# A change to a kernel

A Trainium2 kernel in Tile. Each change is traced through the code before it is run; then its result is given, and at the end why.

## The inputs

From the reference program:

~~~python
D_MODEL = 1024
BATCH = 1
SEQ = 512
DEPTH = 2
HEAD_DIM = 64
MIX_WIDTH = D_MODEL
ATT_Q_HEADS = (MIX_WIDTH // 2) // HEAD_DIM
ATT_KV_HEADS = 2
ATT_GROUP = ATT_Q_HEADS // ATT_KV_HEADS
ATT_WIDTH = ATT_Q_HEADS * HEAD_DIM
ATT_KV_WIDTH = ATT_KV_HEADS * HEAD_DIM
WINDOW = 128
BLOCK = 128
RWKV_HEADS = (MIX_WIDTH // 4) // HEAD_DIM
RWKV_WIDTH = RWKV_HEADS * HEAD_DIM
DECAY_LORA = 64
ICLR_LORA = 64
GATE_LORA = 128
RWKV_GN_EPS = 64e-5
CONV_WIDTH = MIX_WIDTH - ATT_WIDTH - RWKV_WIDTH
CONV_K = 3
ATT_PROJ_WIDTH = ATT_WIDTH + 2 * ATT_KV_WIDTH
RWKV_SIZES = (RWKV_WIDTH, RWKV_WIDTH, RWKV_WIDTH, DECAY_LORA, ICLR_LORA, GATE_LORA)
RWKV_PROJ_WIDTH = 3 * RWKV_WIDTH + DECAY_LORA + ICLR_LORA + GATE_LORA
CONV_PROJ_WIDTH = 3 * CONV_WIDTH
PROJ_WIDTH = ATT_PROJ_WIDTH + RWKV_PROJ_WIDTH + CONV_PROJ_WIDTH
D_FF = 2816
N_MOD = 9
EPS = 1e-6
DEPTH_2 = 1
DSA_PATTERNS = ((128, 1), (512, 4), (2048, 16))
DSA_GROUPS = 3
DSA_HEADS = 8
DSA_HEAD_DIM = 64
DSA_BLOCK = 128
def setup_inputs(seed=0):
    out = dict(first_inputs(seed))
    for name, value in second_inputs(seed + 1).items():
        if name != "x":
            out[name + "_2"] = value
    return out
def setup_inputs(seed=0):
    import zlib
    import numpy as np
    out = dict(_drawn_inputs(seed))
    spreads = {}
    factors = {'att_q_gain': 6.126,
     'att_k_gain': 6.606,
     'att_sinks': 3.67,
     'rwkv_w_w2': 8.0,
     'rwkv_a0': 3.192,
     'rwkv_a_w2': 3.246,
     'rwkv_gn_w': 3.021,
     'rwkv_gn_b': 8.0,
     'gdn_norm_w_2': 6.229,
     'w_up_a_2': 2.825}
    for name, (base, spread) in spreads.items():
        noise = np.random.default_rng([zlib.crc32(name.encode()), seed]).standard_normal(out[name].shape)
        drawn = base * np.exp(spread * noise) if base else spread * noise
        out[name] = jnp.asarray(drawn.astype(out[name].dtype))
    for name, factor in factors.items():
        out[name] = (out[name] * factor).astype(out[name].dtype)
    return out
~~~

## The kernel

This version passes the check below. Parts that the changes do not touch are left out, as marked.

~~~python
from contextlib import ExitStack
import numpy as np
import concourse.bass as bass
import concourse.tile as tile
from concourse import mybir
F32 = mybir.dt.float32
F32R = mybir.dt.float32r
ACT = mybir.ActivationFunctionType
ALU = mybir.AluOpType
PSUM = bass.MemoryType.PSUM
MUL, ADD, SUB, MAX, MIN = ALU.mult, ALU.add, ALU.subtract, ALU.max, ALU.min
D = 1024
T = 512
FF_PARTS = ((0, 8), (8, 7), (15, 7))
NEG = -1.0e30
DECAY_SCALE = float(np.exp(-0.5))
_PRM = {}
_n = 0
for _name, _w in (
    [
        (f"{v}{l}", w)
        for l in range(2)
# ... lines 23 to 30 left out
    _PRM[_name] = (_n, _w)
    _n += _w
NPRM = _n
_CST = {}
_n = 0
for _name, _w in (
    ("ones", 128), ("cols", 4), ("bones", 128), ("ident", 128), ("m_att", 256), ("m_gram", 128), ("m_16", 64),
    ("m_32", 64), ("eye16", 256), ("seg", 512), ("m_dsa", 256), ("m_d4", 128), ("m_d16", 128), ("eye64", 64),
    ("sel", 512), ("n_gram", 128),
):
    _CST[_name] = (_n, _w)
    _n += _w
NCST = _n
NCST1 = _CST["m_dsa"][0]
def _constants():
    f = np.float32
    o = {}
    p = np.arange(128)
    o["ident"] = np.eye(128)
    o["ones"] = np.ones((128, 128))
    o["bones"] = (p[:, None] // 64 == p[None, :] // 64)
    q, k = p[:, None], p[None, :]
    prev_a, cur = np.where(k > q, 0, NEG), np.where(k <= q, 0, NEG)
    o["m_att"] = np.concatenate([prev_a, cur], 1)
    o["m_dsa"] = np.concatenate([np.where(k >= q, 0, NEG), cur], 1)
    o["m_d4"] = cur
    o["m_d16"] = np.where((k <= q) & (k % 4 == q % 4), 0, NEG)
    s, t = (p % 64)[:, None], np.arange(64)[None, :]
    o["m_gram"] = np.concatenate([s < t, s <= t], 1)
    sb, tb = s // 16, t // 16
    o["n_gram"] = np.where(o["m_gram"], 0, NEG)
# ... lines 62 to 64 left out
    o["eye16"] = np.tile(np.eye(16).reshape(1, 256), (128, 1))
    o["seg"] = np.tile((np.arange(512) % 64 != 0)[None], (128, 1))
    sel = np.zeros((128, 4, 128))
# ... lines 68 to 76 left out
    o["cols"] = np.tile(np.array([[10 * np.log(2.0), 1.0, 0.0, 0.0]]), (128, 1))
    rope = np.stack([np.tile(cos.T, (2, 1)), np.tile(sin.T, (2, 1))], 1)
    return np.concatenate([np.asarray(o[n], f).reshape(128, w) for n, (_, w) in _CST.items()], 1), rope
def _fm(v):
    return np.ascontiguousarray(np.asarray(v).reshape(-1, 128).T)
def _blocks(w):
    k, f = w.shape
    return w.reshape(k // 128, 128, f // 128, 128).transpose(2, 1, 0, 3)
def _layout(i):
# ... lines 86 to 90 left out
    for l in range(2):
        for n in ("b_ada", "g_ffn1", "g_mix", "g_ffn2"):
            prm[f"{n}{l}"] = _fm(a[n][l])
        prm[f"qg{l}"] = np.tile(a["att_q_gain"][l], 2)[:, None]
        prm[f"kg{l}"] = np.tile(a["att_k_gain"][l], 2)[:, None]
        prm[f"sink{l}"] = np.tile(a["att_sinks"][l][None], (128, 1))
# ... lines 97 to 107 left out
    prm["gnw"] = np.tile(a["gdn_norm_w_2"][0], 2)[:, None]
# ... lines 109 to 119 left out
    att, rw, cv = np.arange(768), 768 + np.arange(1024), 1792 + np.arange(768)
    cols = np.concatenate([rw, 512 + np.arange(128), qperm, 640 + np.arange(128),
                           cv[256:384], cv[512:640], cv[384:512], cv[640:768], cv[0:256]])
    d["mix_in"] = np.stack([_blocks(a["w_mix_in"][l][:, cols]) for l in range(2)])
    rows = np.concatenate([qperm, 768 + np.arange(256)])
    d["mix_oa"] = np.stack([_blocks(a["w_mix_out"][l][rows]) for l in range(2)])
# ... lines 126 to 134 left out
    d["in_z"] = np.concatenate([_blocks(w[:, 4608:5120]), _blocks(w[:, 6656:7168])])
    d["in_gate"] = np.stack([_blocks(w[:, 7184:8208]), _blocks(w[:, 8208:9232])])
    d["up"] = np.stack([_blocks(a["w_up_a_2"][0]), _blocks(a["w_up_b_2"][0])], 2)
    d["out2"] = _blocks(a["w_out_2"][0])
    return {n: np.ascontiguousarray(v) for n, v in d.items()}
class _Arena:
    home = {}
    def __init__(self, pool=None, n=0, shape=None, dt=None, name=""):
        self.free_ = []
        self.own(*[pool.tile(shape, dt, tag=f"{name}{i}", name=f"{name}{i}") for i in range(n)])
    def own(self, *tiles):
        for t in tiles:
            _Arena.home[id(t)] = self
        self.free_.extend(tiles)
    def some(self, n):
        a = _Arena()
        a.own(*[self.get() for _ in range(n)])
        return a
    def get(self):
        return self.free_.pop(0)
    @staticmethod
    def put(*tiles):
        for t in tiles:
            _Arena.home[id(t)].free_.append(t)
class _Stream:
    def __init__(self, gen):
        self.gen, self.value, self.owed = gen, None, 0.0
    def _step(self):
        try:
            return next(self.gen)
        except StopIteration as e:
            self.gen, self.value = None, e.value
    def pieces(self, us):
        self.owed += us
        while self.gen and self.owed > 0:
            c = self._step()
            if c is None:
                self.owed = 0.0
                break
            self.owed -= c
            yield c
    def push(self, gen):
        old = self.gen
        def both():
            yield from gen
            return (yield from old) if old else None
        self.gen = both()
    def take(self, us):
        for _ in self.pieces(us):
            pass
    def until(self, done):
        while not done():
            assert self._step() is not None or done()
    def rest(self):
        while self.gen:
            c = self._step()
            assert c is not None or not self.gen
            yield c or 0.0
    def finish(self):
        for _ in self.rest():
            pass
        return self.value
def _c8(x):
    return x.rearrange("p (c s) -> p c s", s=64)
def _flat(x):
    return x.rearrange("p a b -> p (a b)")
class _Net:
    def __init__(self, ctx, tc, io):
        self.tc, self.nc, self.io = tc, tc.nc, io
        e = ctx.enter_context
        self.cp = e(tc.tile_pool(name="const", bufs=1))
        gp = e(tc.tile_pool(name="fixed", bufs=1))
        self.res = [gp.tile([128, T], F32, tag=f"res{k}", name=f"res{k}") for k in range(8)]
        self.H = _Arena(gp, 16, [128, T], F32R, "hn")
        self.G = _Arena(gp, 8, [128, T], F32, "g")
        self.S = _Arena(gp, 16, [128, 64], F32, "sm")
        self.wp = e(tc.tile_pool(name="w", bufs=WBUF))
        self.pd = e(tc.tile_pool(name="pd", bufs=2, space=PSUM))
        self.pr = e(tc.tile_pool(name="pr", bufs=3, space=PSUM))
        self.pa = e(tc.tile_pool(name="pa", bufs=2, space=PSUM))
        self.px = e(tc.tile_pool(name="px", bufs=1, space=PSUM))
        self.dp = e(tc.tile_pool(name="scratch", bufs=1, space=bass.MemoryType.DRAM))
        nc = self.nc
        self.prm = self.cp.tile([128, NPRM], F32, name="prm")
        self.cst = self.cp.tile([128, NCST1], F32, name="cst")
        nc.sync.dma_start(self.prm, io["prm"])
        n0 = _CST["bones"][0]
        nc.sync.dma_start(self.cst[:, :n0], io["cst"][:, :n0])
        self.ahead, self.primed, self.fill, self.behind = [], [], _Stream(None), False
        self.mod = [self.cp.tile([128, 72], F32, name=f"mod{l}") for l in range(2)]
    def P(self, name, j=None, n=1):
        o, w = _PRM[name]
        return self.prm[:, o:o + w] if j is None else self.prm[:, o + j:o + j + n]
    def C(self, name):
        o, w = _CST[name]
        return self.cst[:, o:o + w] if o < NCST1 else self.cst2[:, o - NCST1:o - NCST1 + w]
    def psum(self, kind):
        pool = {"d": self.pd, "r": self.pr, "a": self.pa, "x": self.px}[kind]
        return pool.tile([128, T], F32, tag=kind, name=f"p{kind}")
    def tt(self, o, a, b, op, eng=None):
        (eng or self.nc.vector).tensor_tensor(o, a, b, op=op)
    def ts(self, o, a, s0, s1, op0, op1=None, eng=None):
        e = eng or self.nc.vector
        if op1 is None:
            e.tensor_scalar(o, a, s0, None, op0=op0)
        else:
            e.tensor_scalar(o, a, s0, s1, op0=op0, op1=op1)
    def stt(self, o, a, s, b, op0, op1):
        self.nc.vector.scalar_tensor_tensor(o, a, s, b, op0=op0, op1=op1)
    def act(self, o, a, f, **kw):
        self.nc.scalar.activation(o, a, f, **kw)
    def mm(self, o, a, b, start=True, stop=True):
        ins = self.nc.tensor.matmul(o, a, b, start=start, stop=stop)
        if self.behind:
            self.behind = False
            self.pin(ins)
    def take(self, us):
        if us > 0 and self.fill.gen:
            self.behind = False
            self.fill.take(us)
            self.behind = PIN
    def split(self, x, A, eng=None, scale=1.0):
        h, l = A.get(), A.get()
        self.act(h, x, ACT.Copy, scale=scale)
        if scale == 1.0:
            self.tt(l, x, h.bitcast(F32), SUB, eng)
        else:
            self.stt(l, x, scale, h.bitcast(F32), MUL, SUB)
        return h, l
    def load(self, src, n, now=False, into=None):
        nc = self.nc
        if self.ahead and not now:
            return self.ahead.pop(0)
        raw = self.wp.tile([128, 1024], F32, tag="raw", name="raw", bufs=4)
        nc.sync.dma_start(raw[:, :n], src)
        if into:
            wh, wl = into
        else:
            wh = self.wp.tile([128, 1024], F32R, tag="wh", name="wh")
            wl = self.wp.tile([128, 1024], F32R, tag="wl", name="wl")
        nc.scalar.activation(wh[:, :n], raw[:, :n], ACT.Copy)
        nc.gpsimd.tensor_tensor(wl[:, :n], raw[:, :n], wh[:, :n].bitcast(F32), op=SUB)
        return wh, wl
    def mm3_(self, ps, w, xs, off=0, first=True, last=True):
        wh, wl = w
        n = len(xs)
        for k, (xh, xl) in enumerate(xs):
            c = slice(off + k * 128, off + k * 128 + 128)
            self.mm(ps, wh[:, c], xh, first and k == 0, False)
            self.mm(ps, wl[:, c], xh, False, False)
            self.mm(ps, wh[:, c], xl, False, last and k == n - 1)
            yield 0.65
    def mm3(self, *a, **kw):
        _Stream(self.mm3_(*a, **kw)).finish()
    def block_(self, src, xs, kind="d"):
        if self.primed:
            return self.primed.pop(0)
        w = self.load(_flat(src), len(xs) * 128)
        ps = self.psum(kind)
        yield from self.mm3_(ps, w, xs)
        return ps
    def block(self, *a, **kw):
        return _Stream(self.block_(*a, **kw)).finish()
    def log_exp(self):
        self.tables = self.nc.scalar.preload_act_table_set("natural_log_exp_and_others")
        self.pin(self.tables)
    def pin(self, ins):
        self.tc.keep_in_program_order(ins)
    def rsqrt(self, ss, scale, eps, A, floor=False, late=False, cols=slice(None)):
        tiles = A.get(), A.get(), A.get()
        v, y, u = (z[:, cols] for z in tiles)
        ss = ss[:, cols]
        ins = self.nc.vector.tensor_scalar(v, ss, scale, eps, op0=MUL, op1=MAX if floor else ADD)
        if late:
            self.pin(ins)
        with self.tc.issue_after(self.tables.ins):
            if floor:
                self.act(y, v, ACT.Ln, scale=float(2 ** 20))
                self.act(y, y, ACT.Exp, scale=-0.5, bias=self.C("cols")[:, 0:1])
            else:
                self.act(y, v, ACT.Ln)
                self.act(y, y, ACT.Exp, scale=-0.5)
        self.tt(u, y, v, MUL)
        self.tt(u, u, y, MUL)
        self.ts(u, u, -0.5, 1.5, MUL, ADD)
        self.tt(y, y, u, MUL)
        A.put(tiles[0], tiles[2])
        return tiles[1]
    def sums(self):
        nc, G = self.nc, self.G
        acc = None
        ps = self.psum("x")
# ... lines 327 to 342 left out
        nc, G, res = self.nc, self.G, self.res
        hv = (slice(0, T // 2), slice(T // 2, T))
        acc, sq = G.get(), G.get()
# ... lines 346 to 355 left out
        def piece(n, h):
            f, c = order[n], hv[h]
            last[f](h, c)
            if n == 0 and not done:
                return self.act(acc[:, c], res[f][:, c], ACT.Square)
            z = G.get()
            self.act(z[:, c], res[f][:, c], ACT.Square)
            if n == len(order) - 1:
                kept[h] = z
            else:
                self.tt(acc[:, c], acc[:, c], z[:, c], ADD)
                G.put(z)
        def total(h):
            ps = self.psum("xa"[h])
            self.mm(ps[:, hv[h]], self.C("ones"), acc[:, hv[h]], True, False)
            self.mm(ps[:, hv[h]], self.C("ones"), kept[h][:, hv[h]], False, True)
            G.put(kept[h])
            return self.rsqrt(ps, 1.0 / D, 1e-6, G, cols=hv[h])
# ... lines 374 to 376 left out
        n0 = max(1, len(order) // 3)
# ... lines 378 to 395 left out
        ps = [self.psum(kind) for _, kind in blocks]
# ... lines 397 to 422 left out
    def drop(self, pairs):
        for h, l in pairs:
            self.H.put(h, l)
    def ada(self, l, b, late=False):
        raw = self.early.tile([128, D], F32, tag="ada", name="ada", bufs=self.nada)
        self.nc.sync.dma_start(raw, self.io["w_ada"][l, b])
        ins = self.nc.vector.tensor_tensor_reduce(raw, raw, self.ca, 1.0, self.P(f"b_ada{l}", b), MUL, ADD, self.mod[l][:, b:b + 1])
        if late:
            self.pin(ins)
    def modulation(self, l, i, gname):
        g = self.cp.tile([128, 8], F32, name=f"gain{l}{i}")
        m = self.mod[l]
        self.stt(g, m[:, 24 * i + 8:24 * i + 16], 1.0, self.P(f"{gname}{l}"), ADD, MUL)
        return g, m[:, 24 * i:24 * i + 8]
    def gate(self, l, i, half):
        s = self.cp.tile([128, 8], F32, name=f"gate{l}{i}")
        self.ts(s, self.mod[l][:, 24 * i + 16:24 * i + 24], 1.0, half, ADD, MUL)
        return s
    def add_res(self, f, ps, s):
        self.stt(self.res[f], ps, s[:, f:f + 1], self.res[f], MUL, ADD)
    def ffn(self, l, n, hn, i, fill, turn):
        with self.tc.tile_pool(name=f"{n}{l}", bufs=1, reuse_waits="tile") as pool:
            A = _Arena(pool, 16, [128, T], F32R, "act")
            F = _Arena(pool, 4, [128, T], F32, "f")
# ... lines 447 to 473 left out
            for f in range(end, 8):
                w = [pool.tile([128, m * 128], F32R, name=f"last{f}{x}") for x in "hl"]
                last[f] = self.later(f, self.load(_flat(self.io[f"{n}_out{p}"][l, f]), m * 128, into=w), acts, s, "dr"[f % 2])
            return turn(last, list(range(end)))
    def later(self, f, w, xs, s, kind, off=0):
        def do(h, c):
            ps = self.psum(kind)
            self.mm3(ps[:, c], w, [(xh[:, c], xl[:, c]) for xh, xl in xs], off=off)
            if s is None:
                self.tt(self.res[f][:, c], self.res[f][:, c], ps[:, c], ADD)
            else:
                self.stt(self.res[f][:, c], ps[:, c], s[:, f:f + 1], self.res[f][:, c], MUL, ADD)
        return do
    def _diag(self, d):
        return bass.AP(d.tensor, d.offset, [[1040, 128], [64, 16], [1, 16]])
    def _full(self, d, u, h):
        return bass.AP(d.tensor, d.offset + (2 * u + h) * 33280, [[64, 64], [4160, 8], [1, 64]])
    def zero_scratch(self):
# ... lines 492 to 495 left out
        for i in range(2):
            for n in range(3):
                d = self.dp.tile([4 * 33280], F32, tag=f"scr{i}{n}", name=f"scr{i}{n}")
                if n:
                    for r in range(2):
                        nc.sync.dma_start(d[r * 65536:(r + 1) * 65536].rearrange("(p f) -> p f", p=128), z)
                    nc.sync.dma_start(d[131072:133120].rearrange("(p f) -> p f", p=128), z[:, :16])
                self.scr.append(d)
        self.G.put(z)
        n0 = _CST["bones"][0]
        nc.sync.dma_start(self.cst[:, n0:], self.io["cst"][:, n0:NCST1])
    def invert(self, ns, A, which, mix):
        nc = self.nc
        inv, lev = (INV, LEV) if mix else (INV2, LEV2)
        dn, dx, dxt = self.scr[3 * which:3 * which + 3]
        b3 = lambda z: z[:, :256].rearrange("p (i j) -> p i j", i=16)
        tl, tx, tm = A.get(), A.get(), A.get()
        lb, x, xt = b3(tl), b3(tx), tx[:, 256:512].rearrange("p (i j) -> p i j", i=16)
        hv = (slice(0, 64), slice(64, 128))
        for u in range(2):
            for h in range(2):
                nc.scalar.dma_start(self._full(dn, u, h), _c8(ns[u])[hv[h]])
        nc.scalar.dma_start(lb, self._diag(dn))
        nc.vector.tensor_copy(x, b3(self.C("eye16")))
        self.take(inv[0])
        for j in range(15):
            n, m = 15 - j, j + 1
            t3 = tm[:, :n * m].rearrange("p (i c) -> p i c", i=n)
            self.tt(t3, lb[:, j, j + 1:16].unsqueeze(2).to_broadcast([128, n, m]),
                    x[:, j, 0:m].unsqueeze(1).to_broadcast([128, n, m]), MUL)
            self.tt(x[:, j + 1:16, 0:m], x[:, j + 1:16, 0:m], t3, SUB)
            self.take(inv[1])
        nc.vector.tensor_copy(xt, x.rearrange("p i j -> p j i"))
        A.put(tl, tm)
        X, XT = [], []
        for src, scr, dst in ((x, dx, X), (xt, dxt, XT)):
            nc.scalar.dma_start(self._diag(scr), src)
            for u in range(2):
                f = A.get()
                for h in range(2):
                    nc.scalar.dma_start(_c8(f)[hv[h]], self._full(scr, u, h))
                dst.append(f)
        A.put(tx)
        self.take(inv[2])
        bm = lambda m: self.C(m).unsqueeze(1).to_broadcast([128, 8, 64])
        for n, mask in enumerate(("m_16", "m_32")):
            for u in range(2):
                if n == 0:
                    nm = A.get()
                    self.tt(_c8(nm), _c8(ns[u]), bm(mask), MUL, nc.gpsimd)
                else:
                    nm = ns[u]
                    self.tt(_c8(nm), _c8(nm), bm(mask), MUL, nc.gpsimd)
                z = A.get()
                nc.scalar.copy(z, self.quad8(nm, X[u]))
                A.put(nm)
                self.take(lev)
                if n == 0:
                    ps = self.quad8(XT[u], z)
                    self.tt(X[u], X[u], ps, SUB)
                    self.take(lev)
                ps = self.quad8(z, XT[u])
                self.tt(XT[u], XT[u], ps, SUB)
                A.put(z)
                self.take(lev)
        A.put(*X)
        return XT
    def quad8(self, a, b):
        ps = self.psum("r")
        p, a, b = _c8(ps), _c8(a), _c8(b)
        for c in range(8):
            for h in (slice(0, 64), slice(64, 128)):
                self.mm(p[h, c], a[h, c], b[h, c])
        return ps
    def trans8(self, a, kind="r"):
        ident = self.C("ident")
        ps = self.psum(kind)
        p, a = _c8(ps), _c8(a)
        for c in range(8):
            self.mm(p[64:128, c], a[64:128, c], ident[64:128, 64:128])
            self.nc.tensor.transpose(p[0:64, c], a[0:64, c], ident[0:64, 0:64])
        return ps
    def rwkv(self, l, hn, A):
        nc = self.nc
        one = self.cp.tile([128, 16], F32, name=f"rw{l}")
# ... lines 581 to 607 left out
        gd = mixed[7]
        gm = self.C("m_gram").rearrange("p (x s) -> p x s", x=2)
        hv = (slice(0, 64), slice(64, 128))
        take = self.take
        pairs = []
        for b in range(2):
            R, K, V = mixed[b], mixed[2 + b], mixed[4 + b]
# ... lines 615 to 620 left out
            self.act(einc, cl, ACT.Exp)
            self.act(einv, cl, ACT.Exp, scale=-1.0)
            A.put(lw, cl)
            self.ts(a, a, 0.5, 0.5, MUL, ADD)
            sq = A.get()
            self.act(sq, K, ACT.Square, scale=self.P(f"k_k{l}", b))
            ps = self.psum("r")
            self.mm(ps, self.C("bones"), sq)
            A.put(sq)
            rn = self.rsqrt(ps, 1.0, 1e-24, A, floor=True)
            take(PREP[1])
            kk, kf = A.get(), A.get()
            self.stt(kk, K, self.P(f"k_k{l}", b), rn, MUL, MUL)
            self.ts(kf, a, self.P(f"k_a{l}", b), ka1[:, b:b + 1], MUL, ADD)
            self.tt(K, K, kf, MUL)
            A.put(rn)
            self.stt(kf, R, self.P(f"r_k{l}", b), K, MUL, MUL)
            ps = self.psum("r")
            self.mm(ps, self.C("bones"), kf)
            A.put(kf)
            bon = A.get()
            self.tt(bon, V, ps, MUL)
            take(PREP[2])
            ei, kk3 = _c8(einc), _c8(kk)
            KR = [A.get(), A.get()]
# ... lines 646 to 693 left out
        XT = self.invert([d["N"] for d in pairs], A, l, True)
# ... lines 695 to 724 left out
        for b, d in enumerate(pairs):
# ... lines 726 to 728 left out
            for c in range(8):
                q, cc = c // 4, c % 4
                for h in hv:
                    if c:
                        self.mm(ps[h, c], _c8(d["S"])[h, c], d["KRv"][q][h, cc, 1], True, False)
                    self.mm(ps[h, c], _c8(d["U"])[h, c], _c8(d["Arb"])[h, c], not c, True)
            A.put(d["Arb"], d["S"], d["U"], d["einc"], *d["KR"])
            take(TAIL)
            y, sq = d["yp"], A.get()
            self.tt(y, y, pf, ADD)
            pm = self.psum("r")
            self.mm(pm, self.C("bones"), y)
            self.stt(y, pm, -1.0 / 64, y, MUL, ADD)
            self.act(sq, y, ACT.Square)
            take(TAIL)
            pv = self.psum("r")
            self.mm(pv, self.C("bones"), sq)
            rs = self.rsqrt(pv, 1.0 / 64, 64e-5, A)
            take(TAIL)
            self.stt(y, y, self.P(f"gn_w{l}", b), rs, MUL, MUL)
            self.stt(y, y, self.P(f"gn_b{l}", b), d["bon"], ADD, ADD)
            pg = self.psum("r")
            self.mm(pg, g2[:, b * 128:b * 128 + 128], gd)
            self.tt(y, y, pg, MUL)
            take(TAIL)
            A.put(sq, rs, d["bon"])
            out.append(y)
        A.put(gd, lora)
        return out
    def head_norm(self, ps, gain, A):
        nc = self.nc
        q, sq = A.get(), A.get()
        nc.scalar.copy(q, ps)
        self.act(sq, ps, ACT.Square)
        pss = self.psum("a")
        self.mm(pss, self.C("bones"), sq)
        A.put(sq)
        y = self.rsqrt(pss, 1.0 / 64, 1e-6, A)
        self.stt(q, q, gain, y, MUL, MUL)
        A.put(y)
        return q
    def attention_(self, l, hn, A):
        nc = self.nc
        qg = self.cp.tile([128, 1], F32, name=f"qgs{l}")
        self.ts(qg, self.P(f"qg{l}"), 0.125, None, MUL)
        blk = lambda b: self.block_(self.io["mix_in"][l, b], hn)
        ident = self.C("ident")
        kn = self.head_norm((yield from blk(8)), self.P(f"kg{l}"), A)
        yield 0.86
        qn = []
        for g in range(4):
            qn.append(self.head_norm((yield from blk(9 + g)), qg, A))
            yield 0.86
        vf, vt = A.get(), A.get()
        nc.scalar.copy(vf, (yield from blk(13)))
        ps = self.psum("a")
# ... lines 785 to 791 left out
    def scores(self, l, A, i, kv, kn, qn):
# ... lines 793 to 796 left out
        P = [A.get(), A.get()]
# ... lines 798 to 820 left out
        ident = self.C("ident")
# ... lines 822 to 856 left out
    def conv_(self, l, hn, A):
        nc = self.nc
        blk = lambda b: self.block_(self.io["mix_in"][l, b], hn)
        us = []
        for cc in range(2):
# ... lines 862 to 864 left out
            self.tt(cs, cs, h, MUL)
            w = lambda j: self.P(f"conv{l}", 2 * j + cc)
            self.ts(y, cs, w(2), None, MUL)
            self.stt(y[:, 1:], cs[:, :T - 1], w(1), y[:, 1:], MUL, ADD)
            self.stt(y[:, 2:], cs[:, :T - 2], w(0), y[:, 2:], MUL, ADD)
            A.put(cs)
            us.append(y)
        for cc in range(2):
            b = yield from blk(18 + cc)
            self.tt(us[cc], us[cc], b, MUL)
        return us
    def mix(self, l, hn, turn):
        with self.tc.tile_pool(name=f"mix{l}", bufs=1, reuse_waits="tile") as pool:
            A = _Arena(pool, NMIX, [128, T], F32, "m")
            tags = {id(t): f"m{i}" for i, t in enumerate(A.free_)}
            part = lambda: pool.tile([128, T], F32R, tag=tags[id(A.get())], name="part")
            g = [self.G.get() for _ in range(8)]
            A.own(*g)
            B = A.some(17)
            s = self.gate(l, 1, 1.0)
            def side():
                kn, qn, vt = yield from self.attention_(l, hn, B)
                dense = _Stream(self.conv_(l, hn, B))
                ya = yield from self.attend_(l, B, kn, qn, vt, dense)
                yield from dense.rest()
                yc = dense.value
                self.drop(hn)
                ys = [(self.H.get(), self.H.get()) for _ in range(4)]
                for i, y in enumerate(ya):
                    c = slice(i * 128, i * 128 + 128)
                    for q, (yh, yl) in enumerate(ys):
                        yq = y[:, q * 128:q * 128 + 128]
                        self.act(yh[:, c], yq, ACT.Copy)
                        self.tt(yl[:, c], yq, yh[:, c].bitcast(F32), SUB)
                ys += [self.split(y, self.H) for y in yc]
                B.put(*ya, *yc)
                for f in range(8):
                    ps = yield from self.block_(self.io["mix_oa"][l, f], ys)
                    self.add_res(f, ps, s)
                return ys
            self.fill = _Stream(side())
            yr = self.rwkv(l, hn, A)
            ys = self.fill.finish()
            self.fill = _Stream(None)
            self.drop(ys)
            A.put(*yr)
            assert len(A.free_) + len(B.free_) == NMIX + 8, (len(A.free_), len(B.free_))
            A.own(*B.free_)
            A.free_ = [t for t in A.free_ if not any(t is z for z in g) and not any(t is z for z in yr)]
            self.G.own(*[t for t in g if not any(t is z for z in yr)])
            yh = []
            for y in yr:
                h, lo = part(), part()
                self.act(h, y, ACT.Copy)
                self.tt(lo, y, h.bitcast(F32), SUB)
                yh.append((h, lo))
            last = {}
            for q in range(2):
                for r in range(2):
                    w = part(), part()
                    self.load(_flat(self.io["mix_ob"][l, q][:, 2 * r:2 * r + 2].rearrange("p f a b -> p f (a b)")), 512, into=w)
                    for f2 in range(2):
                        f = 4 * q + 2 * r + f2
                        last[f] = self.later(f, w, yh, s, "dr"[f % 2], off=256 * f2)
            out = turn(last, [])
            self.G.own(*[t for t in g if any(t is z for z in yr)])
            return out
    def gdn_gates(self, hn, A):
        ps = self.block(self.io["in_ba"], hn)
        be, x = A.get(), A.get()
        r0, r1 = slice(0, 8), slice(32, 40)
        prm = self.P("ad")
        self.act(be[r0], ps[r0], ACT.Tanh, scale=0.5)
        self.ts(be[r0], be[r0], 0.5, 0.5, MUL, ADD)
        self.act(x[r1], ps[r1], ACT.Identity, bias=prm[r1, 1:2])
        return be, x
    def gdn_decay(self, x, A):
# ... lines 942 to 944 left out
        G, e = A.get(), A.get()
# ... lines 946 to 950 left out
        na = self.cp.tile([128, 1], F32, name="na")
# ... lines 952 to 956 left out
    def gdn_conv_(self, b, hn, A):
        ps = yield from self.block_(self.io["in_gdn"][b], hn)
        y, th = A.get(), A.get()
        w = lambda j: self.P("conv2", 12 * j + b)
        self.act(y, ps, ACT.Copy, scale=w(3))
        for s in (1, 2, 3):
            self.stt(y[:, s:], ps[:, :T - s], w(3 - s), y[:, s:], MUL, ADD)
        self.act(th, y, ACT.Tanh, scale=0.5)
        self.stt(y, th, 1.0, y, ADD, MUL)
        A.put(th)
        return y
    def l2(self, y, f, A, kind):
        sq = A.get()
        self.act(sq, y, ACT.Square, scale=0.5)
        ps = self.psum(kind)
        self.mm(ps, self.C("bones"), sq)
        A.put(sq)
        rn = self.rsqrt(ps, 1.0, 1e-6, A)
        self.stt(y, y, 0.5 * f, rn, MUL, MUL)
        A.put(rn)
    def diag8(self, bc, out, A):
        t = A.get()
        self.tt(_c8(t), _c8(bc), self.C("eye64").unsqueeze(1).to_broadcast([128, 8, 64]), MUL)
        self.nc.vector.tensor_reduce(out, _c8(t), op=ADD, axis=mybir.AxisListType.X)
        A.put(t)
    def gdn_proj_(self, p, hn, A):
        q = yield from self.gdn_conv_(p, hn, A)
        k = yield from self.gdn_conv_(4 + p, hn, A)
        v = yield from self.gdn_conv_(8 + p, hn, A)
        return q, k, v
    def gdn_prep_(self, p, qkv, be, G, A, kind):
        nc = self.nc
        hv = (slice(0, 64), slice(64, 128))
        gm = self.C("n_gram").rearrange("p (x s) -> p x s", x=2)
        sel = self.C("sel").rearrange("p (q m) -> p q m", q=4)
        bc8 = lambda col, w=64: col.unsqueeze(2).to_broadcast([128, 8, w])
        q, k, v = qkv
# ... lines 994 to 997 left out
        col = self.cp.tile([128, 32], F32, name=f"gcol{p}")
        gc, bcol, ekl = col[:, 0:8], col[:, 8:16], col[:, 16:24]
        ps = self.psum(kind)
# ... lines 1001 to 1006 left out
        ps = self.psum(kind)
# ... lines 1008 to 1020 left out
        KQ = [A.get(), A.get()]
# ... lines 1022 to 1045 left out
        ps = self.trans8(k, kind)
# ... lines 1047 to 1049 left out
        ps = self.trans8(v, kind)
# ... lines 1051 to 1054 left out
    def gdn(self, half, pairs, A, O):
# ... lines 1056 to 1058 left out
        XT = self.invert([d["N"] for d in pairs], A, half, False)
# ... lines 1060 to 1089 left out
        for u, d in enumerate(pairs):
# ... lines 1091 to 1093 left out
            for c in range(8):
                for h in hv:
                    if c:
                        self.mm(ps[h, c], _c8(d["S"])[h, c], _c8(d["qe"])[h, c], True, False)
                    self.mm(ps[h, c], _c8(d["U"])[h, c], _c8(d["At"])[h, c], c == 0, True)
            A.put(d["S"], d["qe"], d["U"], d["At"])
            take(TAIL2)
            y, sq = O.get(), A.get()
            nc.scalar.copy(y, pf)
            self.act(sq, pf, ACT.Square)
            self.log_exp()
            pv = self.psum("r")
            self.mm(pv, self.C("bones"), sq)
            A.put(sq)
            rs = self.rsqrt(pv, 1.0 / 64, 1e-6, A)
            self.stt(y, y, self.P("gnw"), rs, MUL, MUL)
            A.put(rs)
            take(TAIL2)
            out.append(y)
        return out
    def dsa_v_(self, half, hn, A, kinds):
        out = []
        for g in range(3):
            ps = [self.psum(kind) for kind in kinds]
            for kk in range(2):
                wh, wl = self.load(_flat(self.io["in_v"][g, half, kk]), 1024)
# ... lines 1120 to 1162 left out
    def probs(self, P, g, b):
        if g:
            return P[1 + g][:, b * 128:b * 128 + 128]
        return P[b // 2].rearrange("p (b k) -> p b k", b=2)[:, b % 2, 0 if b else 128:256]
    def dsa(self, p, qk, V, A, O):
        nc = self.nc
        take = self.take
        ident = self.C("ident")
# ... lines 1171 to 1174 left out
        for h in range(2):
            hs = slice(64 * h, 64 * h + 64)
            P = [A.get() for _ in range(4)]
# ... lines 1178 to 1198 left out
        own, oth = v(72), v(104)
        M = st[:, 136:152].rearrange("p (x b h) -> p x b h", x=2, b=4)
# ... lines 1201 to 1207 left out
        def tiles(h):
            for g in range(3):
                for b in range(4):
                    yield g, b, self.probs(Ps[h], g, b)
# ... lines 1212 to 1229 left out
        ps = self.psum("a")
# ... lines 1231 to 1288 left out
    def twice_silu(self, ps, A):
        th, y = A.get(), A.get()
        self.act(th, ps, ACT.Tanh, scale=0.5)
        self.stt(y, th, 1.0, ps, ADD, MUL)
        A.put(th)
        return y
    def block2(self, hn):
        nc, io = self.nc, self.io
        xd = self.dp.tile([128, 8 * T], F32, tag="xd", name="xd").rearrange("p (k t) -> p k t", k=8)
        for k in range(8):
            nc.sync.dma_start(xd[:, k], self.res[k])
        with self.tc.tile_pool(name="b2", bufs=1, reuse_waits="tile") as pool:
            A = _Arena(pool, NB2, [128, T], F32, "b")
            g8 = [self.G.get() for _ in range(8)]
            A.own(*g8)
            A.own(*self.res)
            cos, sin = A.get(), A.get()
            nc.sync.dma_start(cos, io["rope"][:, 0])
            nc.sync.dma_start(sin, io["rope"][:, 1])
            self.rope = cos, sin
            self.cst2 = pool.tile([128, NCST - NCST1], F32, name="cst2")
            nc.sync.dma_start(self.cst2, io["cst"][:, NCST1:])
            self.sm2 = [self.cp.tile([128, 184], F32, name=f"st{i}") for i in range(2)]
            O, B = A.some(8), A.some(NFILL)
            be, x = self.gdn_gates(hn, O)
            R, gates = {}, [None] * 16
            def z_(name, i, b):
                z = self.twice_silu((yield from self.block_(io["in_z"][b], hn)), B)
                o = R[name][i]
                self.stt(o, o, 0.5, z, MUL, MUL)
                B.put(z)
            def gate_(f, j):
                t = gates[2 * f + j] = B.get()
                self.act(t, (yield from self.block_(io["in_gate"][j, f], hn)), ACT.Tanh, scale=0.5)
            room = lambda n: (lambda: len(B.free_) >= n)
            have = lambda *ks: (lambda: all(k in R for k in ks))
            tasks = [("V0", self.dsa_v_(0, hn, B, "dx"), room(7))]
            tasks += [("qk0", self.dsa_qk_(0, hn, B), room(10))]
# ... lines 1327 to 1334 left out
            def dense():
                while tasks:
                    n = next((n for n, t in enumerate(tasks) if t[2]()), None)
                    if n is None:
                        yield None
                        continue
                    name, gen, _ = tasks.pop(n)
                    R[name] = yield from gen
            def side():
                D = _Stream(dense())
                yield from D.pieces(VFIRST)
                proj = []
                for p in (2, 3):
                    proj.append((yield from self.gdn_proj_(p, hn, B)))
                self.log_exp()
                for p in (2, 3):
                    prep = _Stream(self.gdn_prep_(p, proj[p - 2], be, G, B, "a"))
                    for c in prep.rest():
                        yield c
                        if c != 0.65:
                            yield from D.pieces(c)
                    R[f"prep{p}"] = prep.value
                while D.gen:
                    c = D._step()
                    if D.gen:
                        yield c
# ... lines 1361 to 1363 left out
            G = self.gdn_decay(x, O)
# ... lines 1365 to 1422 left out
    def store(self, tiles):
        for k in range(8):
            self.nc.sync.dma_start(self.io["out"][:, k], tiles[k])
    def start(self):
        nc, io = self.nc, self.io
# ... lines 1428 to 1431 left out
        ps = self.sums()
        gain = self.cp.tile([128, 8], F32, name="gain00")
        m, g = self.mod[0], self.P("g_ffn10")
        hn = []
        def columns(k):
            self.ada(0, k)
            self.ada(0, 8 + k)
            if k < 3:
                self.ahead.append(self.load(_flat(io["ffn1_in"][0, k // 2, k % 2]), 1024, True))
            self.stt(gain[:, k:k + 1], m[:, 8 + k:9 + k], 1.0, g[:, k:k + 1], ADD, MUL)
# ... lines 1442 to 1454 left out
    def run(self, stage="all"):
        io = self.io
        with self.tc.tile_pool(name="early", bufs=1, reuse_waits="tile") as pool:
            self.ca = pool.tile([128, D], F32, name="ca")
            self.nada = 10
            with self.tc.tile_pool(name="start", bufs=1, reuse_waits="tile") as self.early:
# ... lines 1461 to 1471 left out
                    def turn(last, done):
                        return self.turn(last, done, *self.modulation(l, 1, "g_mix"), [(io["mix_in"][l, b], k) for b, k in ((7, "d"), (6, "d"), (2, "r"))])
                elif i == 1:
                    def turn(last, done):
                        return self.turn(last, done, *self.modulation(l, 2, "g_ffn2"), [(io["ffn2_in"][l, x // 2, x % 2], "dr"[x % 2]) for x in range(3)])
                elif l == 0:
                    def turn(last, done):
                        return self.turn(last, done, *self.modulation(1, 0, "g_ffn1"), [(io["ffn1_in"][1, x // 2, x % 2], "dr"[x % 2]) for x in range(3)])
                else:
                    def turn(last, done):
                        return self.turn(last, done, self.P("norm2"), None, [(io["in_ba"], "d"), (io["in_gdn"][0], "d"), (io["in_gdn"][4], "r")])
                name = ("ffn1", "mix", "ffn2")[i]
                if stage == f"{name}_{l}":
                    def turn(last, done):
                        for do in last.values():
                            for h in range(2):
                                do(h, slice(256 * h, 256 * h + 256))
                        self.store(self.res)
# ... lines 1490 to 1496 left out
NMIX = 38
WBUF = 4
NLAST = 2
TURN = 3
NB2 = 38
PREP = (3.3, 3.3, 3.3, 2)
INV = (10, 0.7, 6)
LEV = 2.6
CHAIN = 1.0
TAIL = 1.4
DENSE = 0.7
PIN = False
# ... lines 1509 to 1513 left out
VFIRST = 20
DSA = (2.6, 2, 2.6, 1.3)
NFILL = 26
NDSA = 13
NGDN = 11
def build(tc, io, stage="all"):
    with ExitStack() as ctx:
        _Net(ctx, tc, io).run(stage)
def kernel(**inputs):
# ... lines 1523 to 1527 left out
    io = {n[3:-5]: nc.dram_tensor(n, v.shape, mybir.dt.from_np(v.dtype), kind="ExternalInput").ap() for n, v in arrays.items()}
    io["out"] = nc.dram_tensor("out_0_dram", (128, 8, T), F32, kind="ExternalOutput").ap()
# ... lines 1530 to 1535 left out
~~~

## The check

Each version is built for the chip and then run in the instruction-level simulator with its race detector on. The run must end, and the outputs must be finite and agree with the reference within bounds. A version can fail by a data race, a semaphore race, a deadlock, NaN or inf, wrong values, a read of memory that it has not written, or a refusal by the build. The simulator fills memory that was never written with NaN and refuses most reads of bytes that still belong to an earlier tile. Tile gives a tile its slot at its first write; tiles of one tag take their slots in the order in which the code first writes them, while other ready work may be reordered; a deadlock over slots is found when the kernel is built. The race detector takes semaphore waits and drains, with what follows from them, as order. Queue order serves between TensorE's matmuls and transposes, except in the row-tile case below; on another engine it does not order a compute instruction's write after an earlier compute instruction's read, whatever the distance. It also counts as data races, when nothing orders them, two engines on one PSUM bank and 32-partition quadrant, reads included; two matmuls from different row tiles of one tiling mode into one bank and quadrant; and two Pool instructions in which different Q7 cores both read or both write the same 16 partitions, the cores being counted from each operand's start partition. A wait on an engine's compute instruction covers its earlier compute instructions. Most reads of SBUF or PSUM bytes last written under another tensor's name are refused, padding included.

## Change 1, to the kernel above

~~~diff
--- before.py
+++ after.py
@@ -34,9 +34,9 @@
 _CST = {}
 _n = 0
 for _name, _w in (
-    ("ones", 128), ("cols", 4), ("bones", 128), ("ident", 128), ("m_att", 256), ("m_gram", 128), ("m_16", 64),
+    ("ones", 128), ("cols", 4), ("ident", 128), ("m_att", 256), ("m_gram", 128), ("m_16", 64),
     ("m_32", 64), ("eye16", 256), ("seg", 512), ("m_dsa", 256), ("m_d4", 128), ("m_d16", 128), ("eye64", 64),
-    ("sel", 512), ("n_gram", 128),
+    ("sel", 512), ("n_gram", 128), ("bones", 128),
 ):
     _CST[_name] = (_n, _w)
     _n += _w
@@ -138,10 +138,14 @@
     d["out2"] = _blocks(a["w_out_2"][0])
     return {n: np.ascontiguousarray(v) for n, v in d.items()}
 class _Arena:
-    home = {}
+    home, make, parts = {}, {}, []
     def __init__(self, pool=None, n=0, shape=None, dt=None, name=""):
         self.free_ = []
-        self.own(*[pool.tile(shape, dt, tag=f"{name}{i}", name=f"{name}{i}") for i in range(n)])
+        for i in range(n):
+            m = lambda dt, i=i: pool.tile(shape, dt, tag=f"{name}{i}", name=f"{name}{i}")
+            t = m(dt)
+            _Arena.make[id(t)] = m, dt
+            self.own(t)
     def own(self, *tiles):
         for t in tiles:
             _Arena.home[id(t)] = self
@@ -152,9 +156,21 @@
         return a
     def get(self):
         return self.free_.pop(0)
+    def part(self):
+        t = self.get()
+        m, dt = _Arena.make[id(t)]
+        p = m(F32R)
+        _Arena.home[id(p)], _Arena.make[id(p)] = _Arena.home[id(t)], (m, dt)
+        _Arena.parts.append(p)
+        return p
     @staticmethod
     def put(*tiles):
         for t in tiles:
+            if any(t is p for p in _Arena.parts):
+                _Arena.parts = [p for p in _Arena.parts if p is not t]
+                h, (m, dt) = _Arena.home[id(t)], _Arena.make[id(t)]
+                t = m(dt)
+                _Arena.home[id(t)], _Arena.make[id(t)] = h, (m, dt)
             _Arena.home[id(t)].free_.append(t)
 class _Stream:
     def __init__(self, gen):
@@ -203,8 +219,8 @@
         self.tc, self.nc, self.io = tc, tc.nc, io
         e = ctx.enter_context
         self.cp = e(tc.tile_pool(name="const", bufs=1))
-        gp = e(tc.tile_pool(name="fixed", bufs=1))
-        self.res = [gp.tile([128, T], F32, tag=f"res{k}", name=f"res{k}") for k in range(8)]
+        gp = e(tc.tile_pool(name="fixed", bufs=1, reuse_waits="tile"))
+        self.res = _Arena(gp, 8, [128, T], F32, "res").free_
         self.H = _Arena(gp, 16, [128, T], F32R, "hn")
         self.G = _Arena(gp, 8, [128, T], F32, "g")
         self.S = _Arena(gp, 16, [128, 64], F32, "sm")
@@ -218,7 +234,7 @@
         self.prm = self.cp.tile([128, NPRM], F32, name="prm")
         self.cst = self.cp.tile([128, NCST1], F32, name="cst")
         nc.sync.dma_start(self.prm, io["prm"])
-        n0 = _CST["bones"][0]
+        n0 = _CST["ident"][0]
         nc.sync.dma_start(self.cst[:, :n0], io["cst"][:, :n0])
         self.ahead, self.primed, self.fill, self.behind = [], [], _Stream(None), False
         self.mod = [self.cp.tile([128, 72], F32, name=f"mod{l}") for l in range(2)]
@@ -295,6 +311,15 @@
         return ps
     def block(self, *a, **kw):
         return _Stream(self.block_(*a, **kw)).finish()
+    def heads(self, x, kind, A):
+        ps = self.psum(kind)
+        h, l = A.part(), A.part()
+        self.act(h, x, ACT.Copy)
+        self.tt(l, x, h.bitcast(F32), SUB)
+        self.mm(ps, self.bones, h, True, False)
+        self.mm(ps, self.bones, l, False, True)
+        A.put(h, l)
+        return ps
     def log_exp(self):
         self.tables = self.nc.scalar.preload_act_table_set("natural_log_exp_and_others")
         self.pin(self.tables)
@@ -502,8 +527,14 @@
                     nc.sync.dma_start(d[131072:133120].rearrange("(p f) -> p f", p=128), z[:, :16])
                 self.scr.append(d)
         self.G.put(z)
-        n0 = _CST["bones"][0]
+        n0 = _CST["ident"][0]
         nc.sync.dma_start(self.cst[:, n0:], self.io["cst"][:, n0:NCST1])
+        self.bones = self.cp.tile([128, 128], F32R, name="bones")
+        t = self.G.get()
+        o, w = _CST["bones"]
+        nc.sync.dma_start(t[:, :w], self.io["cst"][:, o:o + w])
+        self.act(self.bones, t[:, :w], ACT.Copy)
+        self.G.put(t)
     def invert(self, ns, A, which, mix):
         nc = self.nc
         inv, lev = (INV, LEV) if mix else (INV2, LEV2)
@@ -624,8 +655,7 @@
             self.ts(a, a, 0.5, 0.5, MUL, ADD)
             sq = A.get()
             self.act(sq, K, ACT.Square, scale=self.P(f"k_k{l}", b))
-            ps = self.psum("r")
-            self.mm(ps, self.C("bones"), sq)
+            ps = self.heads(sq, "r", A)
             A.put(sq)
             rn = self.rsqrt(ps, 1.0, 1e-24, A, floor=True)
             take(PREP[1])
@@ -635,8 +665,7 @@
             self.tt(K, K, kf, MUL)
             A.put(rn)
             self.stt(kf, R, self.P(f"r_k{l}", b), K, MUL, MUL)
-            ps = self.psum("r")
-            self.mm(ps, self.C("bones"), kf)
+            ps = self.heads(kf, "r", A)
             A.put(kf)
             bon = A.get()
             self.tt(bon, V, ps, MUL)
@@ -736,13 +765,11 @@
             take(TAIL)
             y, sq = d["yp"], A.get()
             self.tt(y, y, pf, ADD)
-            pm = self.psum("r")
-            self.mm(pm, self.C("bones"), y)
+            pm = self.heads(y, "r", A)
             self.stt(y, pm, -1.0 / 64, y, MUL, ADD)
             self.act(sq, y, ACT.Square)
             take(TAIL)
-            pv = self.psum("r")
-            self.mm(pv, self.C("bones"), sq)
+            pv = self.heads(sq, "r", A)
             rs = self.rsqrt(pv, 1.0 / 64, 64e-5, A)
             take(TAIL)
             self.stt(y, y, self.P(f"gn_w{l}", b), rs, MUL, MUL)
@@ -760,8 +787,7 @@
         q, sq = A.get(), A.get()
         nc.scalar.copy(q, ps)
         self.act(sq, ps, ACT.Square)
-        pss = self.psum("a")
-        self.mm(pss, self.C("bones"), sq)
+        pss = self.heads(sq, "a", A)
         A.put(sq)
         y = self.rsqrt(pss, 1.0 / 64, 1e-6, A)
         self.stt(q, q, gain, y, MUL, MUL)
@@ -876,8 +902,6 @@
     def mix(self, l, hn, turn):
         with self.tc.tile_pool(name=f"mix{l}", bufs=1, reuse_waits="tile") as pool:
             A = _Arena(pool, NMIX, [128, T], F32, "m")
-            tags = {id(t): f"m{i}" for i, t in enumerate(A.free_)}
-            part = lambda: pool.tile([128, T], F32R, tag=tags[id(A.get())], name="part")
             g = [self.G.get() for _ in range(8)]
             A.own(*g)
             B = A.some(17)
@@ -914,14 +938,14 @@
             self.G.own(*[t for t in g if not any(t is z for z in yr)])
             yh = []
             for y in yr:
-                h, lo = part(), part()
+                h, lo = A.part(), A.part()
                 self.act(h, y, ACT.Copy)
                 self.tt(lo, y, h.bitcast(F32), SUB)
                 yh.append((h, lo))
             last = {}
             for q in range(2):
                 for r in range(2):
-                    w = part(), part()
+                    w = A.part(), A.part()
                     self.load(_flat(self.io["mix_ob"][l, q][:, 2 * r:2 * r + 2].rearrange("p f a b -> p f (a b)")), 512, into=w)
                     for f2 in range(2):
                         f = 4 * q + 2 * r + f2
@@ -968,8 +992,7 @@
     def l2(self, y, f, A, kind):
         sq = A.get()
         self.act(sq, y, ACT.Square, scale=0.5)
-        ps = self.psum(kind)
-        self.mm(ps, self.C("bones"), sq)
+        ps = self.heads(sq, kind, A)
         A.put(sq)
         rn = self.rsqrt(ps, 1.0, 1e-6, A)
         self.stt(y, y, 0.5 * f, rn, MUL, MUL)
@@ -1102,8 +1125,7 @@
             nc.scalar.copy(y, pf)
             self.act(sq, pf, ACT.Square)
             self.log_exp()
-            pv = self.psum("r")
-            self.mm(pv, self.C("bones"), sq)
+            pv = self.heads(sq, "r", A)
             A.put(sq)
             rs = self.rsqrt(pv, 1.0 / 64, 1e-6, A)
             self.stt(y, y, self.P("gnw"), rs, MUL, MUL)
@@ -1306,8 +1328,9 @@
             nc.sync.dma_start(cos, io["rope"][:, 0])
             nc.sync.dma_start(sin, io["rope"][:, 1])
             self.rope = cos, sin
-            self.cst2 = pool.tile([128, NCST - NCST1], F32, name="cst2")
-            nc.sync.dma_start(self.cst2, io["cst"][:, NCST1:])
+            n = _CST["bones"][0]
+            self.cst2 = pool.tile([128, n - NCST1], F32, name="cst2")
+            nc.sync.dma_start(self.cst2, io["cst"][:, NCST1:n])
             self.sm2 = [self.cp.tile([128, 184], F32, name=f"st{i}") for i in range(2)]
             O, B = A.some(8), A.some(NFILL)
             be, x = self.gdn_gates(hn, O)
~~~

### Trace

**1. The diff, hunk by hunk.**
- `_CST`: "bones" moves from third place to last, so NCST1 falls by 128 columns.
- `_Arena`: `make` and `parts` are new. `part()` swaps a tile for an F32R tile of the same tag. `put` swaps a part for a fresh tile of the original dtype.
- `_Net.__init__`: pool "fixed" gets `reuse_waits="tile"`, `res` comes from an arena, and `n0` uses "ident".
- `heads`: two parts, an ACT copy, a DVE subtraction, two F32R matmuls into one bank.
- `zero_scratch`: loads `self.bones` (F32R, 512 B per partition) through a G tile.
- rwkv (four sites), `head_norm`, `l2` and `gdn` call `heads`.
- `mix`: the local `part` and `tags` go; `A.part()` replaces them.
- `block2`: `cst2` stops before "bones".

**2. Constant offsets.** Formerly "ones" 0:128, "cols" 128:132, "bones" at 132. Now "ident" starts at 132, so the first DMA still covers columns 0:132 and the second covers 132:NCST1. `_constants` concatenates in `_CST` order, so DRAM and offsets agree. In `block2`, n is the offset of the last entry, so `cst2` spans m_dsa to n_gram. `C("bones")` would now index beyond `cst2`, but every printed use is replaced. `cst` loses 512 B per partition and `self.bones` adds 512 B. This closes.

**3. Who writes `self.bones`?** A DMA fills `t[:, :w]`, then `self.act(self.bones, t[:, :w], ACT.Copy)` writes all 128 columns. The values 0 and 1 survive rounding to F32R. Tile sees the name and orders the later matmuls. That `zero_scratch` runs before the first `heads` rests on partly left-out lines.

**4. Arithmetic of `heads`.** h = round(x) and l = x − h; `bones·h` starts and `bones·l` accumulates over the same [128, 512] fp32 output. That is 2 KiB, one bank; the Trainium skill says the first matmul of a group clears the written bits over bank and quadrants, and the second adds. Both operands are F32R, and ACT and DVE touch only SBUF here. Does `A.put(h, l)` before the matmuls finish lose data? The replacement tile takes its slot at its first write, after the old tile's accessors, so no.

**5. Object identity in `part` and `put`.** `part()` pops t and makes p of t's tag; `home` and `make` are copied to p. On `put(p)`, `t = m(dt)` makes a third object, which goes into the free list. So one use of `heads` retires the original Python object and leaves a different one for the same slot. Are recycled ids harmful? Entries are overwritten for each new arena tile, and p is held in `parts`, so this closes. `res` is its arena's `free_` list, and `A.own(*self.res)` rehomes the tiles in `block2`, so that closes too.

**6. Who relies on the old objects?** `mix` does:
`g = [self.G.get() for _ in range(8)]`, `A.own(*g)`, and at the end `A.free_ = [t for t in A.free_ if not any(t is z for z in g) ...]` with `self.G.own(*[t for t in g if not any(t is z for z in yr)])`.
Both tests use `is`, and the diff leaves them alone. If `heads` takes a g tile, its replacement is not in `g`: it stays in A, while the retired object is handed back to G. The assert compares counts only, so it sees nothing.

**7. Does `heads` take a g tile?** A starts with m0..m37, then g0..g7. `B = A.some(17)` removes m0..m16, leaving 21 m tiles followed by 8 g tiles. `get` pops the front and `put` appends, so the list rotates.
- Before the first `heads` in rwkv, eight `mixed` tiles, `lora`, lw, cl, einc, einv, a and sq are taken: about 15 gets, plus whatever the left-out lines take. Call it N.
- The printed order then is parts at N+1 and N+2, rsqrt at N+3 to N+5, kk and kf at N+6 and N+7, parts at N+8 and N+9. The first-time g positions are 22 to 29. With N from 13 to 28 at least one part is a g tile: N = 15 gives parts 23 and 24, hence two g tiles.
- If hidden temporaries make N larger, the g tiles have rotated, and later parts remain: a second trip of b, then the tail. Each tail trip takes sq, two parts, two parts, three rsqrt tiles, so four of eight gets are parts. Across rwkv there are 16 parts on a 29-tile list with 8 g tiles.
The exact N is left out, but missing g on every one of them would be unusual.

**8. Following the stale tile.** Say g1 is taken. Three tiles of that tag are first written in this order: old g1 (used before), p (F32R, in rwkv), then a replacement if it is written. The tag has bufs=1. `G.own` returns old g1, and `turn` takes G tiles: `acc, sq = G.get(), G.get()`, `z = G.get()`, and three per rsqrt. These write old g1 again.
- Old g1's release depends on all its accessors, now including the ones in `turn` or later.
- p's first write needs that release.
- `turn` writes squares of `res[f]` after `last[f]`, which uses `yh`, made from `yr`, which depends on p through `heads` and rsqrt.
So p waits on old g1's late use, which waits on p: a cycle. Even if `turn` skips that object, the next taker of G waits behind the residual stream as well. Tile finds slot cycles at build.

**9. Other `mix` lines.** The twelve `A.part()` calls for `yh` and weights may now pull g-tag replacements left in A. They have a `make` entry, so no KeyError, but their slot is the one old g1 holds, which adds to the same cycle. B holds only m tiles, and its replacements stay homed to B, so attention is unaffected.

**10. Tile counts.** `heads` takes two more tiles while sq is held. Whether B's 17, A's 29 and the `room(...)` gates suffice depends on left-out lines; an empty `free_` would raise at `pop(0)` during tracing. `block2`'s return of g8 is left out as well.

**11. Weighing.** The arithmetic, constants and new writer close. The identity filter in `mix` does not: a retired G tile goes back into use while its slot's successor must already have been written. It depends only on one `heads` part landing on a g tile in rwkv, which the rotation makes very likely in layer 0. A starved arena is possible but unseen. The forecast is a deadlock over slots, found at the build.

Verdict before the run: it deadlocks (chance of passing: 14 in 100).

### Result

The version deadlocked.

~~~text
DeadlockException: Deadlock detected!
Tile g5_3253 (needed by I-3255, InstActivation from kernel.py::261) is waiting for a slot of tag 'g5' (without tag= or offset=, a tile's tag is its name) of pool 'fixed' (bufs=1); all of that tag's slots are held by g5_90.
Tile m19_5153 (needed by I-5157, InstActivation from kernel.py::291) is waiting for a slot of tag 'm19' (without tag= or offset=, a tile's tag is its name) of pool 'mix0' (bufs=1); all of that tag's slots are held by m19_2950.
Tile m36_5159 (needed by I-5163, InstActivation from kernel.py::291) is waiting for a slot of tag 'm36' (without tag= or offset=, a tile's tag is its name) of pool 'mix0' (bufs=1); all of that tag's slots are held by m36_2967.
Tile raw_5252 (needed by I-5253, InstDMACopy from kernel.py::285) is waiting for a slot of tag 'raw' (without tag= or offset=, a tile's tag is its name) of pool 'w' (bufs=4); all of that tag's slots are held by raw_5149, raw_5155, raw_5161, raw_5167.
Tile m28_5165 (needed by I-5169, InstActivation from kernel.py::291) is waiting for a slot of tag 'm28' (without tag= or offset=, a tile's tag is its name) of pool 'mix0' (bufs=1); all of that tag's slots are held by m28_2959.
If the tiles on a line above must be live at the same time, raise bufs= for their tag or give some of them another tag.
  line 1553, in kernel: with _tile.TileContext(nc) as tc:
~~~

## Trying a fix

Steps 6 and 8 found it: g5_3253 waits for g5_90, the retired object that mix handed back to G. The m19, m36, m28 and raw lines are likely its consequences. The repair must resolve g to each slot's current object before both filters.

~~~diff
--- before.py
+++ after.py
@@ -935,4 +935,5 @@
             assert len(A.free_) + len(B.free_) == NMIX + 8, (len(A.free_), len(B.free_))
             A.own(*B.free_)
+            g = [next(t for t in A.free_ if _Arena.make[id(t)][0] is _Arena.make[id(z)][0]) for z in g]
             A.free_ = [t for t in A.free_ if not any(t is z for z in g) and not any(t is z for z in yr)]
             self.G.own(*[t for t in g if not any(t is z for z in yr)])
~~~

Every replacement keeps its slot's maker function, and after the assert all 46 slots are in A.free_, so each lookup finds one tile. G then receives only current tiles, and at least 36 remain in A for the twelve parts. The filters and the final return work unchanged. The remaining risk is a similar stale holder in left-out lines of block2, or a value or slot fault that the deadlock hid. A pass is more likely than not. Chance of passing: 72 in 100.

The patched version passed the check.

The pass confirms that stale objects in `g` caused the deadlock and that no second fault lay behind it; the patched version was not run on a chip. The patch cures the fault and adds no order beyond what the slots need. It gives up nothing of the change: `heads` keeps its F32R matmuls, and G receives the same slots as before. The forecast's worry about `block2` rested on left-out lines, and no fault showed there.

## Why change 1 failed

The rule that decides the case comes from the check's stated slot rules: tiles of one tag are first written in code order, and with bufs=1 the next one waits for the last use of the tile before it. A retired object that is used again moves that last use past its successor's first write.

Before the change rwkv swapped no tile, and the local `part()` ran only after the filter had taken the g tiles out of A.

On a chip. The build stops while the instructions are being ordered, so no program exists and nothing reaches a chip.

The trace in hindsight. Steps 6 to 8 decided it, and they hold: identity filter, swapped g tile, stale object reused in `turn`. Recounts agree: 38 − 17 = 21 m tiles plus 8 g tiles make 29; 15 listed gets; 16 parts in rwkv; 12 `A.part()` calls in `mix`.

Step 7 rested on left-out lines for N and judged a hit on a g tile very likely; the message bears it out with another g tile than the illustrated g1. Step 8 leaned on the partly printed `turn`. Step 10's possible starved arena is absent: the failing build got past tracing without an empty `pop(0)`, and the patched version, which keeps the same arena sizes, passes. Step 3's open point about when `self.bones` is written is settled by that pass too.

To carry over. When an allocator begins replacing tile objects on release, check every saved list and `is` comparison of the old objects. A stale one returned to a pool and then used again extends the old tile's life past its slot's successor.
